# A change to a kernel

A Trainium2 kernel in Tile for eight cores. Each change is traced through the code before it is run; then its result is given, and at the end why.

## The inputs

From the reference program:

~~~python
D_MODEL = 1024
BATCH = 1
SEQ = 256
DEPTH = 2
MIX_A = 512
SGU_GROUPS = 4
SGU_DG = MIX_A // SGU_GROUPS
CHUNK = 128
N_Q_HEADS = 8
N_KV_HEADS = 2
HEAD_DIM = 64
GQ = N_Q_HEADS // N_KV_HEADS
MIX_B = N_Q_HEADS * HEAD_DIM
MIX_WIDTH = MIX_A + MIX_B
WINDOW = 128
BLOCK = 128
N_BUCKETS = 32
MAX_DISTANCE = 128
D_FF = 2816
IN_COLS = 2 * MIX_A + MIX_B + 2 * N_KV_HEADS * HEAD_DIM
EPS = 1e-6
NEG_INF = -1e30
kernel_name = "hybrid_sgu_swa_macaron_encoder"
_drawn_inputs = setup_float32
def setup_float32(seed: int = 0) -> dict:
    key = jax.random.key(0)
    ks = jax.random.split(key, 20)
    f = jnp.float32
    nrm = lambda k, shape, scale: jax.random.normal(k, shape, f) * scale
    gain = lambda k, shape: 1.0 + 0.05 * jax.random.normal(k, shape, f)
    return {
        "x": jax.random.normal(ks[0], (BATCH, SEQ, D_MODEL), f),
        "ffn1_norm": gain(ks[1], (DEPTH, D_MODEL)),
        "ffn1_w_in": nrm(ks[2], (DEPTH, D_MODEL, 2 * D_FF), D_MODEL ** -0.5),
        "ffn1_w_out": nrm(ks[3], (DEPTH, D_FF, D_MODEL), D_FF ** -0.5),
        "mix_norm": gain(ks[4], (DEPTH, D_MODEL)),
        "w_mix_in": nrm(ks[5], (DEPTH, D_MODEL, IN_COLS), D_MODEL ** -0.5),
        "sgu_norm": gain(ks[6], (DEPTH, MIX_A)),
        "sgu_w": nrm(ks[7], (DEPTH, SGU_GROUPS, CHUNK, CHUNK), 0.5 * CHUNK ** -0.5),
        "sgu_b": gain(ks[8], (DEPTH, SGU_GROUPS, CHUNK)),
        "q_norm": gain(ks[9], (DEPTH, HEAD_DIM)),
        "k_norm": gain(ks[10], (DEPTH, HEAD_DIM)),
        "sink": nrm(ks[11], (DEPTH, N_Q_HEADS), 0.5),
        "rel_bias": nrm(ks[12], (N_BUCKETS, N_Q_HEADS), 0.5),
        "w_mix_out": nrm(ks[13], (DEPTH, MIX_WIDTH, D_MODEL), MIX_WIDTH ** -0.5),
        "ffn2_norm": gain(ks[14], (DEPTH, D_MODEL)),
        "ffn2_w_in": nrm(ks[15], (DEPTH, D_MODEL, 2 * D_FF), D_MODEL ** -0.5),
        "ffn2_w_out": nrm(ks[16], (DEPTH, D_FF, D_MODEL), D_FF ** -0.5),
    }
def setup_float32(seed=0):
    import zlib
    import numpy as np
    out = dict(_drawn_inputs(seed))
    spreads = {}
    factors = {'sgu_norm': 3.929, 'q_norm': 8.0, 'k_norm': 8.0, 'sink': 8.0}
    for name, (base, spread) in spreads.items():
        noise = np.random.default_rng([zlib.crc32(name.encode()), seed]).standard_normal(out[name].shape)
        drawn = base * np.exp(spread * noise) if base else spread * noise
        out[name] = __import__('jax').numpy.asarray(drawn.astype(out[name].dtype))
    for name, factor in factors.items():
        out[name] = (out[name] * factor).astype(out[name].dtype)
    return out
def setup_inputs():
    return {k: jnp.asarray(v).astype(jnp.bfloat16) for k, v in setup_float32(0).items()}
~~~

## The kernel

This version passes the check below.

~~~python
import math
import ml_dtypes
import numpy as np
from concourse import mybir
import concourse.bass as bass
BF = mybir.dt.bfloat16
HF = mybir.dt.float16
F32 = mybir.dt.float32
A = mybir.AluOpType
AF = mybir.ActivationFunctionType
AX = mybir.AxisListType
ET = mybir.EngineType
G8 = [list(range(8))]
ALL = ("core_a", "core_b", "hbm")
D = 1024
EPS = 1e-6
GC = math.sqrt(2.0 / math.pi)
EHI = float(ml_dtypes.bfloat16(EPS / D))
ELO = float(ml_dtypes.bfloat16(EPS / D - EHI))
FF = ((1, 0), (2, 0), (1, 1), (2, 1))
def input_shard_spec():
    return {
        "ffn1_w_out": (None, ALL, None),
        "w_mix_out": (None, None, ALL),
        "mix_norm": (None, ALL),
        "ffn2_norm": (None, ALL),
        "sgu_norm": (None, ALL),
        "sgu_w": (None, ("core_a", "core_b"), None, None),
        "sgu_b": (None, ("core_a", "core_b"), None),
        "sink": (None, ALL),
        "rel_bias": (None, ALL),
    }
def _bucket(rel):
    nb, max_dist = 16, 128
    ret = (rel > 0).astype(np.int32) * nb
    n = np.abs(rel)
    me = nb // 2
    large = me + (np.log(np.maximum(n, 1).astype(np.float32) / me) / math.log(max_dist / me) * (nb - me)).astype(np.int32)
    large = np.minimum(large, nb - 1)
    return ret + np.where(n < me, n, large).astype(np.int32)
def _consts():
    c = np.zeros((33, 512), np.float32)
    t = np.arange(512) - 255
    b = _bucket(t)
    ok = np.abs(t) <= 128
    for i in range(512):
        c[b[i] if ok[i] else 32, i] = 1.0
    return c.astype(ml_dtypes.bfloat16)
def kernel(tc, ins, outs):
    nc = tc.nc
    PE, V, S, P = nc.tensor, nc.vector, nc.scalar, nc.gpsimd
    x, out = ins["x"], outs[0]
    const_d = nc.inline_tensor(_consts(), name="k_consts")
    vskew = nc.dram_tensor("vskew", [128, 512], BF, kind="Internal")
    with (
        tc.sbuf_pool(name="wp", bufs=1) as wp,
        tc.sbuf_pool(name="rp", bufs=1) as rp,
        tc.sbuf_pool(name="sb", bufs=1) as sb,
        tc.sbuf_pool(name="sb2", bufs=2) as sb2,
        tc.psum_pool(name="ps", bufs=1) as ps,
    ):
        pid = nc.sync.partition_id()
        ra = {s: [rp.tile([128, 8, 128], HF, name=f"ra{s}{h}") for h in range(2)] for s in (0, 2, 3)}
        rcs = {s: [rp.tile([64, 8, 128], HF, name=f"rcs{s}{h}") for h in range(2)] for s in (1, 4)}
        rca = {s: [rp.tile([64, 8, 128], HF, name=f"rca{s}{h}") for h in range(2)] for s in (1, 4)}
        rh = [[rp.tile([(128, 128, 96)[k], 8, 128], HF, name=f"rh{k}{h}") for h in range(2)] for k in range(3)]
        rg = [[rp.tile([128, 8, 128], HF if s < 5 else BF, name=f"rg{s}{h}") for h in range(2)] for s in range(6)]
        rs = [[rp.tile([8, 128], BF, name=f"rs{s}{h}") for h in range(2)] for s in range(5)]
        shared = [t[:] for grp in (*ra.values(), *rcs.values(), *rca.values(), *rh, *rg, *rs) for t in grp]
        cst = wp.tile([33, 512], BF, name="cst")
        ident = wp.tile([128, 128], BF, name="ident")
        identh = wp.tile([128, 128], HF, name="identh")
        idhalf = wp.tile([128, 128], HF, name="idhalf")
        identf = wp.tile([128, 128], F32, name="identf")
        ident2 = wp.tile([128, 128], F32, name="ident2")
        ones = wp.tile([128, 128], BF, name="ones")
        onesh = wp.tile([128, 64], HF, name="onesh")
        blk = wp.tile([128, 128], BF, name="blk")
        ehi = wp.tile([8, 128], BF, name="ehi")
        elo = wp.tile([8, 128], BF, name="elo")
        eps1 = wp.tile([128, 1], F32, name="eps1")
        eps2 = wp.tile([128, 1], F32, name="eps2")
        xa = [wp.tile([128, 1024], BF, name=f"xa{h}") for h in range(2)]
        xo = [wp.tile([128, 128], BF, name=f"xo{h}") for h in range(2)]
        grow = wp.tile([13, 128], BF, name="grow")
        gcol = wp.tile([128, 13], F32, name="gcol")
        wg, wu, wo = {}, {}, {}
        for f, l in FF:
            wg[f, l] = wp.tile([128, 8, 352], BF, name=f"wg{f}{l}")
            wu[f, l] = wp.tile([128, 8, 352], BF, name=f"wu{f}{l}")
            wo[f, l] = wp.tile([128, 3, 1024] if (f, l) != (2, 1) else [128, 3, 8, 128], BF, name=f"wo{f}{l}")
        wm = [wp.tile([128, 8, 384], BF, name=f"wm{l}") for l in range(2)]
        wmo = [wp.tile([64, 2, 8, 128], BF, name=f"wmo{l}") for l in range(2)]
        wsn = wp.tile([128, 2, 128], BF, name="wsn")
        wsT = [wp.tile([128, 128], BF, name=f"wsT{l}") for l in range(2)]
        brow = wp.tile([1, 2, 128], BF, name="brow")
        gqr = wp.tile([2, 64], BF, name="gqr")
        gkr = wp.tile([2, 64], BF, name="gkr")
        gqk2 = wp.tile([2, 2, 64], F32, name="gqk2")
        gqkc = wp.tile([128, 2], F32, name="gqkc")
        gs = wp.tile([128, 2, 64], BF, name="gs")
        snk = wp.tile([128, 2], BF, name="snk")
        relc = wp.tile([33, 1], BF, name="relc")
        bias = [[wp.tile([128, 258], BF, name=f"bias{l}{h}") for h in range(2)] for l in range(2)]
        vb16 = wp.tile([128, 512], BF, name="vb16")
        wz = vb16
        zz = [wp.tile([128, 256], HF, name=f"zz{h}") for h in range(2)]
        mk = wp.tile([1, 1], F32, name="mk")
        wq = []
        def pbank(shape, dt, name, tag):
            n = 2048 // (4 if dt == F32 else 2)
            t = ps.tile([128, n], dt, name=name, tag=tag)
            v = t[0 : shape[0], 0 : math.prod(shape[1:])]
            return v if len(shape) == 2 else v.rearrange("p (a b) -> p a b", b=shape[2])
        def dep(a, b):
            tc.add_manual_dep(a.ins, b.ins.name, mybir.DependencyInfo(mybir.DependencyClass.Sync, mybir.DependencyReason.DATA), reason="pace")
        def release(us, inst=None):
            while wq and us >= wq[0][0] - 0.05:
                c, fn = wq.pop(0)
                us -= c
                i = fn()
                if inst is not None:
                    dep(i, inst)
        def ld_in(f, l):
            w = ins[f"ffn{f}_w_in"][l, :, :]
            def one(t, o, c):
                return 1.08, lambda: nc.sync.dma_start(out=t[f, l][:, 4 * c : 4 * c + 4, :], in_=w[512 * c : 512 * c + 512, bass.ds(pid * 352 + o, 352)].rearrange("(r p) c -> p r c", p=128))
            wq.extend([one(wg, 0, 0), one(wg, 0, 1), one(wu, 2816, 0), one(wu, 2816, 1)])
        def ld_out(f, l):
            w = ins[f"ffn{f}_w_out"][l, :, :]
            t = wo[f, l]
            for k in range(3):
                n = (128, 128, 96)[k]
                if (f, l) == (2, 1):
                    s = w[:, bass.ds(pid * 128, 128)].rearrange("(r q) d -> r q d", q=352)[:, 128 * k : 128 * k + n, :].rearrange("r p d -> p r d")
                    for c in range(2):
                        wq.append((0.73, lambda s=s, n=n, k=k, c=c: nc.sync.dma_start(out=t[0:n, k, 4 * c : 4 * c + 4, :], in_=s[:, 4 * c : 4 * c + 4, :])))
                else:
                    s = w[128 * k : 128 * k + n, :] if f == 1 else w[bass.ds(pid * 352 + 128 * k, n), :]
                    wq.append((0.75, lambda s=s, n=n, k=k: nc.sync.dma_start(out=t[0:n, k, :], in_=s)))
        def ld_mix(l):
            w = ins["w_mix_in"][l, :, :]
            offs = [1024 + 64 * pid, 1536 + 64 * (pid // 4), 64 * pid, 512 + 64 * pid, 576 + 64 * pid - 128 * (pid % 2), 1664 + 64 * (pid // 4)]
            def one(i, o):
                return 0.73, lambda: nc.sync.dma_start(out=wm[l][:, :, 64 * i : 64 * i + 64], in_=w[:, bass.ds(o, 64)].rearrange("(r p) c -> p r c", p=128))
            wq.extend(one(i, o) for i, o in enumerate(offs))
            v = ins["w_mix_out"][l, :, :]
            for i in range(2):
                wq.append((0.73, lambda i=i: nc.sync.dma_start(out=wmo[l][:, i, :, :], in_=v[512 * i : 512 * i + 512, :].rearrange("(r p) d -> p r d", p=64))))
        with tc.manual_schedule(engines={ET.PE, ET.DVE, ET.Activation, ET.Pool, ET.SP}):
            ld_in(1, 0)
            ld_out(1, 0)
            ld_mix(0)
            for f, l in ((2, 0), (1, 1)):
                ld_in(f, l)
                ld_out(f, l)
            ld_mix(1)
            ld_in(2, 1)
            ld_out(2, 1)
            S.dma_start(out=xa[0][:], in_=x[0, 0:128, :])
            S.dma_start(out=grow[0:8, :], in_=ins["ffn1_norm"][0, :].rearrange("(s p) -> s p", p=128))
            S.preload_act_table_set("natural_log_exp_and_others")
            release(1.08)
            nc.sync.dma_start(out=xa[1][:], in_=x[0, 128:256, :])
            release(3.3)
            release(2.3)
            for h in range(2):
                nc.sync.dma_start(out=xo[h][:], in_=x[0, 128 * h : 128 * h + 128, bass.ds(pid * 128, 128)])
            nc.sync.dma_start(out=grow[8:9, :], in_=ins["ffn1_norm"][1:2, bass.ds(pid * 128, 128)])
            nc.sync.dma_start(out=wsn[:], in_=ins["sgu_w"][:, 0, :, :].rearrange("l p q -> p l q"))
            P.memset(identf[:], 0.0)
            P.affine_select(out=identf[:], in_=identf[:], compare_op=A.not_equal, fill=1.0, base=0, pattern=[[-1, 128]], channel_multiplier=1)
            P.dma_start(out=cst[:], in_=const_d[:, :])
            P.dma_start(out=relc[0:32, :], in_=ins["rel_bias"][:, :])
            P.dma_start(out=grow[9:11, :], in_=ins["mix_norm"][:, :])
            P.dma_start(out=grow[11:13, :], in_=ins["ffn2_norm"][:, :])
            P.dma_start(out=gqr[:], in_=ins["q_norm"][:, :])
            P.dma_start(out=gkr[:], in_=ins["k_norm"][:, :])
            V.memset(wz[:], 0.0)
            V.memset(ones[:], 1.0)
            V.memset(onesh[:], 1.0)
            V.memset(eps1[:], EPS)
            V.memset(eps2[:], EPS * EPS)
            V.memset(relc[32:33, :], -1.0e30)
            V.tensor_copy(ident[:], identf[:])
            V.memset(blk[:], 0.0)
            V.memset(blk[0:64, 0:64], 1.0 / 64)
            V.memset(blk[64:128, 64:128], 1.0 / 64)
            V.memset(ehi[:], EHI)
            V.memset(elo[:], ELO)
            for h in range(2):
                V.memset(zz[h][:, 128:256], 0.0)
            V.tensor_copy(identh[:], identf[:])
            P.tensor_scalar(out=ident2[:], in0=identf[:], scalar1=2.0, scalar2=None, op0=A.mult)
            V.tensor_scalar(out=idhalf[:], in0=identf[:], scalar1=0.5, scalar2=None, op0=A.mult)
            with tc.collective(replica_groups=G8, shared_outs=shared, sems=len(shared)) as cc:
                sem_i = [0]
                def xchg(dst, src, **kw):
                    s = cc.sems[sem_i[0]]
                    sem_i[0] += 1
                    inc = cc.remote_dma_broadcast_einops(dst, src, remote_sem=s, **kw)
                    cc.wait_inc(s, inc, acquire=[dst])
                def a2a(dst, src):
                    xchg(dst[:], src[:], rearrange="R p S f -> S p R f")
                def mark():
                    return P.memset(mk[:], 0.0)
                def ag(dst, src, pat="R p f -> S p R f"):
                    xchg(dst[:], src[:], repeat=pat)
                xin, rows, ss0 = [None, None], [None, None], [None, None]
                xold, xg = [None, None], [None, None]
                xin0 = [wp.tile([128, 8, 128], HF, name=f"xin0{h}") for h in range(2)]
                def init_half(h):
                    pts = [pbank([128, 4, 128], BF, name=f"pt{h}{c}", tag=(("o0", "o1"), ("t", "u2"))[h][c]) for c in range(2)]
                    if h == 0:
                        pgc = pbank([128, 8], BF, name="pgc", tag="st")
                        PE.transpose(pgc[:], grow[0:8, :], ident[0:8, 0:8])
                        V.tensor_copy(gcol[:, 0:8], pgc[:])
                    for r in range(8):
                        PE.transpose(pts[r // 4][:, r % 4, :], xa[h][:, 128 * r : 128 * r + 128], ident[:])
                    sq = sb.tile([128, 1024], BF, name="sq0", tag=f"po{h}")
                    ss0[h] = sb.tile([128, 1], F32, name="ss0", tag=f"ss0{h}")
                    S.activation(sq[:], xa[h][:], AF.Square, accum_out=ss0[h][:])
                    for c in range(2):
                        V.tensor_tensor(out=xin0[h][:, 4 * c : 4 * c + 4, :], in0=pts[c][:], in1=gcol[:, 4 * c : 4 * c + 4].unsqueeze(2).to_broadcast([128, 4, 128]), op=A.mult)
                    xin[h] = xin0[h]
                pend = [[], []]
                def warm(tag, n, c=512):
                    t = pbank([128, 512], F32, name="warm", tag=tag)
                    for _ in range(n):
                        PE.matmul(t[:, 0:c], ident[:], wz[:, 0:c], start=True, stop=True)
                NEXT = {9: 11, 11: 8, 8: 10, 10: 12}
                def flush(h, n=9):
                    for _ in range(n):
                        if pend[h]:
                            pend[h].pop(0)()
                def bc_mm(h, o):
                    if rows[h] is None:
                        PE.matmul(o, ss0[h][:].to_broadcast([128, 128]), identf[:], start=True, stop=True)
                    else:
                        PE.matmul(o, ones[0:8, :], rows[h][:], start=True, stop=True)
                def rstd1(src, name, scale, eps):
                    t = sb.tile([128, src.shape[-1]], F32, name="ln" + name, tag="ln" + name)
                    S.activation(t[:], src, AF.Ln, scale=scale, bias=eps[:])
                    return t
                def rstd2(o, t):
                    S.activation(o, t[:], AF.Exp, scale=-0.5)
                def rstd(o, src, name, scale, eps):
                    rstd2(o, rstd1(src, name, scale, eps))
                def ffn_norm(h):
                    pbc = pbank([128, 128], F32, name="pbc", tag="st")
                    bc_mm(h, pbc[:])
                    ibc = sb2.tile([128, 128], HF, name="ibc", tag=f"ibc{h}")
                    rstd(ibc[:], pbc[:], "bc", 1.0 / D, eps1)
                    return ibc
                def ffn_in(h, f, l, mid=lambda n: None, ibc=None, send=None):
                    xi, g_w, u_w = xin[h], wg[f, l], wu[f, l]
                    cols = [(0, 128), (128, 256), (256, 352)]
                    pg = pbank([128, 2, 128], F32, name="pg", tag="g")
                    pg2 = pbank([96, 128], F32, name="pg2", tag="t")
                    pu0 = pbank([128, 128], F32, name="pu0", tag="u" if send else "o1")
                    pu1 = pbank([128, 128], F32, name="pu1", tag="red" if send else "u")
                    pu2 = pbank([96, 128], F32, name="pu2", tag="u2")
                    def mm(o, w, c, rr=range(8)):
                        for r in rr:
                            PE.matmul(o, w[:, r, c[0] : c[1]], xi[:, r, :], start=(r == 0), stop=(r == 7))
                    pgs = (pg[:, 0, :], pg[:, 1, :], pg2[:])
                    pus = (pu0[:], pu1[:], pu2[:])
                    mm(pg[:, 0, :], g_w, cols[0])
                    if late:
                        flush(1 - h, 1)
                        ibc = ffn_norm(h)
                        late.pop()
                        flush(1 - h, 2)
                    mm(pg[:, 1, :], g_w, cols[1], range(4))
                    if ibc is None:
                        ibc = ffn_norm(h)
                    mm(pg[:, 1, :], g_w, cols[1], range(4, 8))
                    mm(pg2[:], g_w, cols[2])
                    if len(pend[1 - h]) == 1:
                        flush(1 - h)
                    mm(pu0[:], u_w, cols[0])
                    mm(pu1[:], u_w, cols[1])
                    if len(pend[1 - h]) == 4:
                        flush(1 - h, 1)
                    mm(pu2[:], u_w, cols[2])
                    return chain(pgs, pus, ibc, mid, send)()
                def chain(pgs, pus, ibc, mid=None, send=None):
                    gg = sb2.tile([128, 3, 128], HF, name="gg", tag="gg")
                    ee = sb.tile([128, 3, 128], F32, name="ee", tag="ee")
                    sl = sb2.tile([128, 3, 128], HF, name="sl", tag="sl")
                    uu = sb.tile([128, 3, 128], HF, name="uu", tag="uu")
                    hh = sb2.tile([128, 3, 128], HF, name="hh", tag="hh")
                    rn = (128, 128, 96)
                    def at(t, i):
                        return t[0 : rn[i], i, :]
                    def e(i):
                        S.activation(at(ee, i), at(gg, i), AF.Exp, scale=-1.0)
                    def n(i):
                        S.activation(at(ee, i), at(ee, i), AF.Ln, bias=1.0)
                    def g(i):
                        S.activation(at(sl, i), at(ee, i), AF.Exp, scale=-1.0)
                    def u(i):
                        V.tensor_tensor(out=at(uu, i), in0=pus[i], in1=ibc[0 : rn[i], :], op=A.mult)
                    def w(i):
                        V.tensor_tensor(out=at(sl, i), in0=at(sl, i), in1=at(gg, i), op=A.mult)
                    def o(i):
                        V.tensor_tensor(out=at(hh, i), in0=at(sl, i), in1=at(uu, i), op=A.mult)
                        if send:
                            send(i, at(hh, i))
                    for i in range(3):
                        V.tensor_tensor(out=at(gg, i), in0=pgs[i], in1=ibc[0 : rn[i], :], op=A.mult)
                    for fn, i in ((e, 0), (e, 1), (n, 0), (n, 1), (g, 0), (g, 1), (e, 2), (n, 2), (g, 2)):
                        fn(i)
                    def second():
                        for fn, i in ((w, 0), (w, 1), (w, 2), (u, 0), (o, 0), (u, 1), (o, 1), (u, 2), (o, 2)) if mid is None else ((u, 0), (u, 1), (w, 0), (w, 1), (o, 0), (mid, 3), (o, 1), (u, 2), (w, 2), (mid, 2), (o, 2)):
                            fn(i)
                        return hh
                    return second
                def ffn_out(h, f, l, st, mid):
                    hh = hhs[h]
                    w = wo[f, l]
                    o0 = pbank([128, 4, 128], F32, name="o0", tag="o0")
                    o1 = pbank([128, 4, 128], F32, name="o1", tag="o1")
                    for k in range(3):
                        n = (128, 128, 96)[k]
                        for d in range(8):
                            if d == 4:
                                mid(k)
                            o = (o0, o1)[d // 4]
                            PE.matmul(o[:, d % 4, :], w[0:n, k, 128 * d : 128 * d + 128], hh[0:n, k, :], start=(k == 0 and d % 4 == 0), stop=(k == 2 and d % 4 == 3))
                    po = sb.tile([128, 8, 128], HF, name="po", tag=f"po{h}")
                    V.tensor_copy(po[:, 0:4, :], o0[:])
                    S.activation(po[:, 4:8, :], o1[:], AF.Copy)
                    a2a(ra[st][h], po)
                    release(2.0 if h and st in (0, 3) else 2.9, mark())
                def finish_half(h, st, red, gi):
                    xs = sb.tile([128, 128], HF, name="xs", tag=f"xs{h}")
                    V.scalar_tensor_tensor(out=xs[:], in0=red[:], scalar=gcol[:, gi : gi + 1], in1=xg[h][:], op0=A.mult, op1=A.add)
                    ag(rg[st][h], xs)
                    if (st, h) in ((2, 0), (2, 1), (3, 0)):
                        release(0.75, mark())
                def next_x(h, red):
                    xn = sb2.tile([128, 128], F32, name="xn", tag=f"xold{h}")
                    V.tensor_tensor(out=xn[:], in0=red[:], in1=xold[h][:], op=A.add)
                    sq = sb.tile([128, 128], BF, name="sq", tag=f"sq{h}")
                    S.activation(sq[:], xn[:], AF.Square)
                    xold[h] = xn
                    return sq
                def stats(h, st, sq, gi):
                    xn = xold[h]
                    prow = pbank([1, 128], F32, name="prow", tag="st")
                    PE.matmul(prow[:], ones[:, 0:1], sq[:], start=True, stop=True)
                    row = sb.tile([1, 128], BF, name="row", tag=f"row{h}")
                    S.activation(row[:], prow[:], AF.Copy)
                    ag(rs[st][h], row, "R p f -> S (R p) f")
                    if h == 1 and st in (0, 1, 3, 4):
                        release(4.8 if st in (0, 3) else 3.8, mark())
                    if h == 0 and st in (1, 4):
                        release(1.1, mark())
                    if gi != 12:
                        ng = NEXT[gi]
                        xg[h] = sb2.tile([128, 128], F32, name="xgn", tag=f"xg{h}")
                        P.tensor_scalar(out=xg[h][:], in0=xn[:], scalar1=gcol[:, ng : ng + 1], scalar2=None, op0=A.mult)
                    xin[h], rows[h] = rg[st][h], rs[st][h]
                def reduce_to_next(h, st, gi):
                    box = []
                    def part1():
                        red = pbank([128, 128], F32, name="red", tag="red")
                        for s in range(8):
                            PE.matmul(red[:], idhalf[:], ra[st][h][:, s, :], start=(s == 0), stop=(s == 7))
                        box.append(red)
                    return [part1, lambda: finish_half(h, st, box[0], gi), lambda: box.append(next_x(h, box[0])), lambda: stats(h, st, box[1], gi)]
                hhs = [None, None]
                late = []
                def do_first(f, l, st, gi):
                    cols = [(0, 128), (128, 256), (256, 352)]
                    bank, ibc, ch = {}, [None, None], [None, None]
                    for h in range(2):
                        for t in range(2):
                            bank[h, t] = None
                    def view(h, t):
                        return [bank[h, t][0 : c[1] - c[0], k, :] for k, c in enumerate(cols)]
                    def part(h, t, c):
                        w = (wg, wu)[t][f, l]
                        if c == 0:
                            bank[h, t] = pbank([128, 3, 128], F32, name=f"f{h}{t}", tag=("g", "u", "t")[2 * h + t])
                        v = view(h, t)
                        for k in (0, 2, 1):
                            for r in range(4 * c, 4 * c + 4):
                                PE.matmul(v[k], w[:, r, cols[k][0] : cols[k][1]], xin[h][:, r, :], start=(k == 0 and r == 0), stop=(k == 1 and r == 7))
                    def first(h):
                        ch[h] = chain(view(h, 0), view(h, 1), ibc[h])
                    part(0, 0, 0)
                    init_half(1)
                    ibc[0] = ffn_norm(0)
                    part(0, 0, 1)
                    part(1, 0, 0)
                    part(0, 1, 0)
                    first(0)
                    setup_res()
                    part(0, 1, 1)
                    hhs[0] = ch[0]()
                    part(1, 0, 1)
                    ibc[1] = ffn_norm(1)
                    pu = [pbank([c[1] - c[0], 128], F32, name="pu", tag=t) for c, t in zip(cols, ("g", "u", "u2"))]
                    ch[1] = chain(view(1, 0), [p[:] for p in pu], ibc[1])
                    ffn_out(0, f, l, st, lambda k: None)
                    for p, c in zip(pu, cols):
                        for r in range(8):
                            PE.matmul(p[:], wu[f, l][:, r, c[0] : c[1]], xin[1][:, r, :], start=(r == 0), stop=(r == 7))
                    pend[0] = reduce_to_next(0, st, gi)
                    hhs[1] = ch[1]()
                    rest_a()
                    rest_b()
                    ffn_out(1, f, l, st, lambda k: None)
                    setup_g()
                    pend[1] = reduce_to_next(1, st, gi)
                def do_ffn(f, l, st, gi):
                    for h in range(2):
                        flush(h)
                        hhs[h] = ffn_in(h, f, l, lambda n: flush(1 - h, 1) if len(pend[1 - h]) == n else None)
                        ffn_out(h, f, l, st, lambda k: flush(1 - h) if k == 2 else None)
                        pend[h] = reduce_to_next(h, st, gi)
                def do_last():
                    f, l, st = 2, 1, 5
                    w = wo[f, l]
                    fin = [None, None]
                    bcs = [None, None]
                    for h in range(2):
                        flush(h)
                        if bcs[h] is None:
                            bcs[h] = ffn_norm(h) if h else None
                        ffn_in(h, f, l, ibc=bcs[h], send=lambda i, t, h=h: xchg(rh[i][h][:], t, repeat="R p f -> S p R f"))
                        if h == 0:
                            bcs[1] = ffn_norm(1)
                        fin[h] = pbank([128, 128], F32, name="fin", tag=("o0", "o1")[h])
                        PE.matmul(fin[h][:], xold[h][:], ident2[:], start=True, stop=False)
                    for h in range(2):
                        red = fin[h]
                        for k in range(3):
                            for r in range(8):
                                PE.matmul(red[:], rh[k][h][:, r, :], w[0 : (128, 128, 96)[k], k, r, :], start=False, stop=(k == 2 and r == 7))
                        xs = sb.tile([128, 128], BF, name="xsf", tag=f"xsf{h}")
                        ev = V.tensor_scalar(out=xs[:], in0=red[:], scalar1=0.5, scalar2=None, op0=A.mult)
                        ag(rg[st][h], xs)
                    for h in range(2):
                        i = nc.sync.dma_start(out=out[0, 128 * h : 128 * h + 128, :], in_=rg[st][h][:].rearrange("p a b -> p (a b)"))
                        if h == 0:
                            dep(i, ev)
                def do_mix(l, st, gi):
                    pqk, pz, pzu, pss, sm, sqk, qkT, vbt, iv, ibc, pexp, den, psc, red = ([None] * 2 for _ in range(14))
                    tt, sg, yy, rv = ([None] * 2 for _ in range(4))
                    V_ = (128, slice(0, 128))
                    U_ = (64, slice(128, 256))
                    VU = (128, slice(0, 256))
                    def head_mm(h, i):
                        if i:
                            bc_mm(h, sm[h][:, 0:128])
                        else:
                            PE.matmul(sm[h][:, 128:129], rows[h][:], ones[0:8, 0:1], start=True, stop=True)
                    lns = [[None, None], [None, None]]
                    def head_ln(h, i):
                        c = (slice(128, 129), slice(0, 128))[i]
                        lns[h][i] = rstd1(sm[h][:, c], ("iv", "bc")[i] + str(h), 1.0 / D, eps1)
                    def head_ex(h, i):
                        if i:
                            ibc[h] = sb.tile([128, 128], HF, name="ibcm", tag=f"ibc{h}")
                            rstd2(ibc[h][:], lns[h][1])
                        else:
                            iv[h] = sb.tile([128, 1], F32, name="iv", tag=f"iv{h}")
                            rstd2(iv[h][:], lns[h][0])
                    def pqk_mm(h):
                        pqk[h] = pbank([128, 128], F32, name="pqk", tag=("g", "u")[h])
                        pz[h] = pbank([128, 192], F32, name="pz", tag=("u2", "t")[h])
                        pzu[h] = pbank([64, 128], F32, name="pzu", tag=("t", "u2")[h])
                        sm[h] = pbank([128, 132], F32, name="sm", tag=("o0", "o1")[h])
                        pss[h] = pbank([128, 128], F32, name="pss", tag=("o1", "o0")[h])
                        for r in range(8):
                            PE.matmul(pqk[h][:, 0:128], wm[l][:, r, 0:128], xin[h][:, r, :], start=(r == 0), stop=(r == 7))
                        sqk[h] = sb.tile([128, 128], BF, name="sqk", tag=f"sqk{h}")
                        S.activation(sqk[h][:], pqk[h][:, 0:128], AF.Square)
                    def pss_mm(h, i):
                        q = pss[h]
                        if i:
                            PE.matmul(q[:], blk[:], sqk[h][:], start=False, stop=True)
                        else:
                            PE.matmul(q[:], ehi[:], rows[h][:], start=True, stop=False)
                            PE.matmul(q[:], elo[:], rows[h][:], start=False, stop=False)
                    def pz_mm(h, c):
                        for r in range(4 * c, 4 * c + 4):
                            PE.matmul(pz[h][:, 0:192], xin[h][:, r, :], wm[l][:, r, 192:384], start=(r == 0), stop=(r == 7))
                    def pzu_mm(h, c):
                        for r in range(4 * c, 4 * c + 4):
                            PE.matmul(pzu[h][:], wm[l][:, r, 128:192], xin[h][:, r, :], start=(r == 0), stop=(r == 7))
                    rqk = [None, None]
                    nms = [None, None]
                    def nrm(h):
                        rqk[h] = sb.tile([128, 128], F32, name="rqk", tag=f"rqk{h}")
                        rstd(rqk[h][:], pss[h][:], f"qk{h}", 1.0, eps2)
                    def qk(h):
                        qkT[h] = sb.tile([64, 2, 128], HF, name="qkT", tag=f"qkT{h}")
                        V.scalar_tensor_tensor(out=qkT[h][:, 1, :], in0=pqk[h][64:128, 0:128], scalar=gqkc[64:128, l : l + 1], in1=rqk[h][64:128, :], op0=A.mult, op1=A.mult)
                        V.tensor_tensor(out=qkT[h][:, 0, :], in0=pqk[h][0:64, 0:128], in1=rqk[h][0:64, :], op=A.mult)
                    def zv(h):
                        V.tensor_scalar(out=zz[h][:, 0:128], in0=pz[h][:, 0:128], scalar1=iv[h][:], scalar2=None, op0=A.mult)
                        tt[h] = sb.tile([128, 256], F32, name="z2", tag=f"z2{h}")
                        sg[h] = sb.tile([128, 256], HF, name="sg", tag=f"sg{h}")
                        yy[h] = sb.tile([128, 256], HF, name="y", tag=f"y{h}")
                    def zu(h):
                        V.tensor_tensor(out=zz[h][0:64, 128:256], in0=pzu[h][:], in1=ibc[h][0:64, :], op=A.mult)
                    def vb(h):
                        vbt[h] = sb.tile([128, 64], HF, name="vbt", tag=f"vbt{h}")
                        S.activation(vbt[h][:], pz[h][:, 128:192], AF.Copy, scale=iv[h][:])
                    def z2(h, p):
                        n, c = p
                        S.activation(tt[h][0:n, c], zz[h][0:n, c], AF.Square, scale=math.sqrt(0.044715))
                    def z3(h, p, E=V):
                        n, c = p
                        E.scalar_tensor_tensor(out=tt[h][0:n, c], in0=tt[h][0:n, c], scalar=1.0, in1=zz[h][0:n, c], op0=A.add, op1=A.mult)
                    def e1(h, p):
                        n, c = p
                        S.activation(tt[h][0:n, c], tt[h][0:n, c], AF.Exp, scale=-2.0 * GC)
                    def e2(h, p):
                        n, c = p
                        S.activation(tt[h][0:n, c], tt[h][0:n, c], AF.Ln, bias=1.0)
                    def e3(h, p):
                        n, c = p
                        S.activation(sg[h][0:n, c], tt[h][0:n, c], AF.Exp, scale=-1.0)
                    def gl(h, p, E=V):
                        n, c = p
                        E.tensor_tensor(out=yy[h][0:n, c], in0=sg[h][0:n, c], in1=zz[h][0:n, c], op=A.mult)
                    ssvs, vns = [None] * 2, [None] * 2
                    def ssv(h):
                        y = yy[h]
                        ssvs[h] = sb.tile([128, 1], F32, name="ssv", tag=f"ssv{h}")
                        junk = sb.tile([128, 128], BF, name="junk", tag="junk")
                        V.scalar_tensor_tensor(out=junk[:], in0=y[:, 0:128], scalar=1.0, in1=y[:, 0:128], op0=A.mult, op1=A.mult, accum_out=ssvs[h][:])
                    def rvs(h):
                        rv[h] = sb.tile([128, 1], F32, name="rv", tag=f"rv{h}")
                        rstd2(rv[h][:], rstd1(ssvs[h][:], f"rv{h}", 1.0 / 128, eps1))
                    def vn(h):
                        vns[h] = sb.tile([128, 64], HF, name="vn", tag=f"vn{h}")
                        V.scalar_tensor_tensor(out=vns[h][:], in0=yy[h][:, 0:64], scalar=rv[h][:], in1=gs[:, l, :], op0=A.mult, op1=A.mult)
                    psgs = [None] * 2
                    def gate_b(h):
                        psg = psgs[h] = pbank([64, 128], F32, name="psg", tag="st")
                        PE.matmul(psg[:], ones[0:1, 0:64], brow[:, l, :], start=True, stop=False)
                    def gate_w(h):
                        PE.matmul(psgs[h][:], vns[h][:], wsT[l][:], start=False, stop=True)
                    def gate2(h):
                        cs = sb.tile([64, 128], HF, name="cs", tag=f"cs{h}")
                        V.tensor_tensor(out=cs[:], in0=psgs[h][:], in1=yy[h][0:64, 128:256], op=A.mult)
                        ag(rcs[st][h], cs)
                    def att_b(h):
                        psc[h] = pbank([128, 257], F32, name="psc", tag=("red", "g")[h])
                        PE.matmul(psc[h][:], ident[:], bias[l][h][:, 0:257], start=True, stop=False)
                    def scores(h, bs):
                        for b in bs:
                            PE.matmul(psc[h][:, 128 * b : 128 * b + 128], qkT[h][:, 0, :], qkT[b][:, 1, :], start=False, stop=(b == 1))
                    def att_m(h):
                        nm = nms[h] = sb.tile([128, 1], F32, name="nm", tag=f"nm{h}")
                        V.tensor_reduce(out=nm[:], in_=psc[h][:], axis=AX.X, op=A.min)
                    def att_e(h):
                        nm = nms[h]
                        pexp[h] = sb.tile([128, 257], HF, name="pexp", tag=f"pexp{h}")
                        den[h] = sb.tile([128, 1], F32, name="den", tag=f"den{h}")
                        S.activation(pexp[h][:], psc[h][:], AF.Exp, bias=nm[:], scale=-1.0, accum_out=den[h][:])
                    rdens = [None, None]
                    rb, pdg, ppT, pT, pao = [None] * 2, [None] * 2, [None] * 2, [None] * 2, [None] * 2
                    def att_x(h):
                        ppT[h] = pbank([128, 2, 128], HF, name="ppT", tag=("t", "u")[h])
                        for b in range(2):
                            PE.transpose(ppT[h][:, b, :], pexp[h][:, 128 * b : 128 * b + 128], identh[:])
                    def att_t(h):
                        pT[h] = sb.tile([128, 2, 128], HF, name="pT", tag=f"pT{h}")
                        V.tensor_copy(pT[h][:], ppT[h][:])
                    def att_r(h):
                        rden = rdens[h] = sb.tile([128, 1], F32, name="rden", tag=f"rden{h}")
                        V.reciprocal(rden[:], den[h][:])
                    def att_d(h):
                        rden = rdens[h]
                        pdg[h] = sb.tile([128, 128], HF, name="pdg", tag=f"pdg{h}")
                        V.tensor_scalar(out=pdg[h][:], in0=identh[:], scalar1=rden[:], scalar2=None, op0=A.mult)
                    def att_b2(h):
                        pr = pbank([64, 128], F32, name="pr", tag=("red", "g")[h])
                        PE.matmul(pr[:], onesh[:], pdg[h][:], start=True, stop=True)
                        rb[h] = sb.tile([64, 128], HF, name="rb", tag=f"rb{h}")
                        S.activation(rb[h][:], pr[:], AF.Copy)
                    def att_p(h):
                        pao[h] = pbank([64, 128], F32, name="pao", tag=("o0", "o1")[h])
                        for b in range(2):
                            PE.matmul(pao[h][:], vbt[b][:], pT[h][:, b, :], start=(b == 0), stop=(b == 1))
                    def att_o(h):
                        ca = sb.tile([64, 128], HF, name="ca", tag=f"ca{h}")
                        V.tensor_tensor(out=ca[:], in0=pao[h][:], in1=rb[h][:], op=A.mult)
                        ag(rca[st][h], ca)
                        if h:
                            release(0.75, mark())
                    def mout(h, i):
                        if red[h] is None:
                            red[h] = pbank([128, 128], F32, name="redm", tag=("red", "o1")[h])
                            first = True
                        else:
                            first = False
                        src = (rcs, rca)[i][st][h]
                        for r in range(8):
                            PE.matmul(red[h][:], wmo[l][:, i, r, :], src[:, r, :], start=(first and r == 0), stop=(not first and r == 7))
                    def tail(h):
                        box = []
                        return [lambda: finish_half(h, st, red[h], gi), lambda: box.append(next_x(h, red[h])), lambda: stats(h, st, box[0], gi)]
                    flush(0)
                    if not l:
                        rest_c()
                        warm("g", 3)
                        flush(1, 3)
                    pqk_mm(0)
                    pz_mm(0, 0)
                    head_mm(0, 0)
                    head_ln(0, 0)
                    pss_mm(0, 0)
                    pss_mm(0, 1)
                    nrm(0)
                    head_mm(0, 1)
                    pz_mm(0, 1)
                    head_ex(0, 0)
                    head_ln(0, 1)
                    head_ex(0, 1)
                    if l:
                        flush(1, 3)
                    qk(0)
                    zv(0)
                    pzu_mm(0, 0)
                    pzu_mm(0, 1)
                    flush(1)
                    zu(0)
                    vb(0)
                    z2(0, VU)
                    z3(0, VU)
                    e1(0, VU)
                    att_b(0)
                    att_b(1)
                    scores(0, [0])
                    warm("st", 1)
                    pqk_mm(1)
                    head_mm(1, 0)
                    head_ln(1, 0)
                    e2(0, VU)
                    pss_mm(1, 0)
                    warm("st", 1)
                    pss_mm(1, 1)
                    nrm(1)
                    head_mm(1, 1)
                    head_ex(1, 0)
                    e3(0, VU)
                    head_ln(1, 1)
                    head_ex(1, 1)
                    pz_mm(1, 0)
                    pz_mm(1, 1)
                    qk(1)
                    scores(0, [1])
                    scores(1, [0, 1])
                    pzu_mm(1, 0)
                    pzu_mm(1, 1)
                    gl(0, VU)
                    att_m(0)
                    vb(1)
                    att_e(0)
                    ssv(0)
                    zv(1)
                    z2(1, V_)
                    rvs(0)
                    att_m(1)
                    att_e(1)
                    gate_b(0)
                    warm("o0", 1)
                    att_x(0)
                    warm("o0", 1)
                    att_r(0)
                    att_d(0)
                    att_b2(0)
                    att_t(0)
                    vn(0)
                    z3(1, V_)
                    e1(1, V_)
                    att_p(0)
                    att_x(1)
                    gate_w(0)
                    warm("o1", 3)
                    att_o(0)
                    att_r(1)
                    zu(1)
                    gate2(0)
                    att_d(1)
                    att_t(1)
                    e2(1, V_)
                    e3(1, V_)
                    att_b2(1)
                    att_p(1)
                    gate_b(1)
                    gl(1, V_)
                    z2(1, U_)
                    ssv(1)
                    att_o(1)
                    rvs(1)
                    z3(1, U_)
                    e1(1, U_)
                    vn(1)
                    e2(1, U_)
                    e3(1, U_)
                    warm("u2", 2, 128)
                    mout(0, 1)
                    mout(0, 0)
                    pend[0] = tail(0)
                    flush(0, 2)
                    mout(1, 1)
                    gate_w(1)
                    gl(1, U_)
                    gate2(1)
                    warm("u2", 2)
                    flush(0)
                    warm("u2", 2)
                    pend[1] = [lambda: mout(1, 0)] + tail(1)
                    late.append(1)
                def setup_res():
                    pv = pbank([128, 512], F32, name="pv", tag="red")
                    PE.matmul(pv[:], relc[:].to_broadcast([33, 128]), cst[:], start=True, stop=True)
                    S.activation(vb16[:], pv[:], AF.Copy, scale=-1.0)
                def setup_g():
                    for i in range(2):
                        V.scalar_tensor_tensor(out=gqk2[:, i, :], in0=gqr[:], scalar=-0.125, in1=gkr[:], op0=A.mult, op1=A.mult)
                def rest_a():
                    px = pbank([128, 528], BF, name="px", tag="red")
                    PE.transpose(px[:, 512:525], grow[:], ident[0:13, 0:13])
                    for h in range(2):
                        PE.transpose(px[:, 128 * h : 128 * h + 128], xo[h][:], ident[:])
                    V.tensor_copy(gcol[:, 8:13], px[:, 520:525])
                    for h in range(2):
                        xold[h] = sb2.tile([128, 128], F32, name=f"xold{h}", tag=f"xold{h}")
                        V.tensor_copy(xold[h][:], px[:, 128 * h : 128 * h + 128])
                    P.dma_start(out=vskew[:, :], in_=vb16[:])
                def rest_b():
                    for h in range(2):
                        xg[h] = sb2.tile([128, 128], F32, name=f"xg{h}", tag=f"xg{h}")
                        P.tensor_scalar(out=xg[h][:], in0=xold[h][:], scalar1=gcol[:, 9:10], scalar2=None, op0=A.mult)
                    for l in range(2):
                        for h in range(2):
                            P.tensor_scalar(out=bias[l][h][:, 256:257], in0=snk[:, l : l + 1], scalar1=-1.0, scalar2=None, op0=A.mult)
                    for h in range(2):
                        nc.sync.dma_start(out=bias[0][h][:, 0:256], in_=bass.AP(vskew, 255 - 128 * h, [[511, 128], [1, 256]]))
                def rest_c():
                    px = pbank([128, 256], BF, name="px2", tag="u2")
                    for l in range(2):
                        PE.transpose(px[:, 128 * l : 128 * l + 128], wsn[:, l, :], ident[:])
                    pq = pbank([128, 2], F32, name="pq", tag="t")
                    PE.transpose(pq[:], gqk2[:].rearrange("l a b -> l (a b)"), identf[0:2, 0:2])
                    V.tensor_copy(gqkc[:], pq[:])
                    for l in range(2):
                        V.tensor_copy(wsT[l][:], px[:, 128 * l : 128 * l + 128])
                warm("red", 4)
                init_half(0)
                P.dma_start(out=brow[:], in_=ins["sgu_b"][:, 0, :].unsqueeze(0))
                P.dma_start(out=snk[:], in_=ins["sink"].rearrange("l o -> o l").partition_broadcast(128).rearrange("p o l -> p (o l)"))
                warm("red", 1)
                release(2.25)
                nc.sync.dma_start(out=gs[:], in_=ins["sgu_norm"][:, :].partition_broadcast(128))
                do_first(1, 0, 0, 9)
                do_mix(0, 1, 11)
                for h in range(2):
                    P.tensor_copy(bias[1][h][:, 0:256], bias[0][h][:, 0:256])
                do_ffn(2, 0, 2, 8)
                do_ffn(1, 1, 3, 10)
                do_mix(1, 4, 12)
                do_last()
~~~

## The check

Each version is built for the chip and then run in the instruction-level simulator with its race detector on. The run must end, and the outputs must be finite and agree with the reference within bounds. A version can fail by a data race, a semaphore race, a deadlock, NaN or inf, wrong values, a read of memory that it has not written, or a refusal by the build. The simulator fills memory that was never written with NaN and refuses most reads of bytes that still belong to an earlier tile. Tile gives a tile its slot at its first write; tiles of one tag take their slots in the order in which the code first writes them, while other ready work may be reordered; a deadlock over slots is found when the kernel is built.

## Change 1, to the kernel above

~~~diff
--- before.py
+++ after.py
@@ -284,7 +284,7 @@
                         flush(1 - h, 1)
                     mm(pu2[:], u_w, cols[2])
                     return chain(pgs, pus, ibc, mid, send)()
-                def chain(pgs, pus, ibc, mid=None, send=None):
+                def chain(pgs, pus, ibc, mid=None, send=None, hook=None):
                     gg = sb2.tile([128, 3, 128], HF, name="gg", tag="gg")
                     ee = sb.tile([128, 3, 128], F32, name="ee", tag="ee")
                     sl = sb2.tile([128, 3, 128], HF, name="sl", tag="sl")
@@ -311,12 +311,16 @@
                         V.tensor_tensor(out=at(gg, i), in0=pgs[i], in1=ibc[0 : rn[i], :], op=A.mult)
                     for fn, i in ((e, 0), (e, 1), (n, 0), (n, 1), (g, 0), (g, 1), (e, 2), (n, 2), (g, 2)):
                         fn(i)
+                        if hook and fn is e and i == 1:
+                            hook()
                     def second():
-                        for fn, i in ((w, 0), (w, 1), (w, 2), (u, 0), (o, 0), (u, 1), (o, 1), (u, 2), (o, 2)) if mid is None else ((u, 0), (u, 1), (w, 0), (w, 1), (o, 0), (mid, 3), (o, 1), (u, 2), (w, 2), (mid, 2), (o, 2)):
+                        for fn, i in ((w, 0), (w, 1), (u, 0), (w, 2), (o, 0), (u, 1), (o, 1), (u, 2), (o, 2)) if not hook else ((w, 0), (u, 0), (w, 1), (o, 0), (u, 1), (o, 1), (w, 2), (u, 2), (o, 2)) if mid is None else ((u, 0), (u, 1), (w, 0), (w, 1), (o, 0), (mid, 3), (o, 1), (u, 2), (w, 2), (mid, 2), (o, 2)):
                             fn(i)
                         return hh
                     return second
                 def ffn_out(h, f, l, st, mid):
+                    out_send(h, st, out_mm(h, f, l, mid))
+                def out_mm(h, f, l, mid):
                     hh = hhs[h]
                     w = wo[f, l]
                     o0 = pbank([128, 4, 128], F32, name="o0", tag="o0")
@@ -328,11 +332,14 @@
                                 mid(k)
                             o = (o0, o1)[d // 4]
                             PE.matmul(o[:, d % 4, :], w[0:n, k, 128 * d : 128 * d + 128], hh[0:n, k, :], start=(k == 0 and d % 4 == 0), stop=(k == 2 and d % 4 == 3))
-                    po = sb.tile([128, 8, 128], HF, name="po", tag=f"po{h}")
-                    V.tensor_copy(po[:, 0:4, :], o0[:])
-                    S.activation(po[:, 4:8, :], o1[:], AF.Copy)
+                    return o0, o1
+                def out_send(h, st, os, us=None, half=None):
+                    po = half or sb.tile([128, 8, 128], HF, name="po", tag=f"po{h}")
+                    V.tensor_copy(po[:, 0:4, :], os[0][:])
+                    if not half:
+                        S.activation(po[:, 4:8, :], os[1][:], AF.Copy)
                     a2a(ra[st][h], po)
-                    release(2.0 if h and st in (0, 3) else 2.9, mark())
+                    release(us or (2.0 if h and st == 3 else 2.9), mark())
                 def finish_half(h, st, red, gi):
                     xs = sb.tile([128, 128], HF, name="xs", tag=f"xs{h}")
                     V.scalar_tensor_tensor(out=xs[:], in0=red[:], scalar=gcol[:, gi : gi + 1], in1=xg[h][:], op0=A.mult, op1=A.add)
@@ -353,8 +360,10 @@
                     row = sb.tile([1, 128], BF, name="row", tag=f"row{h}")
                     S.activation(row[:], prow[:], AF.Copy)
                     ag(rs[st][h], row, "R p f -> S (R p) f")
+                    if h == 0 and st == 0:
+                        release(1.5, mark())
                     if h == 1 and st in (0, 1, 3, 4):
-                        release(4.8 if st in (0, 3) else 3.8, mark())
+                        release(5.3 if st == 0 else 4.8 if st in (0, 3) else 3.8, mark())
                     if h == 0 and st in (1, 4):
                         release(1.1, mark())
                     if gi != 12:
@@ -398,21 +407,23 @@
                     part(0, 1, 0)
                     first(0)
                     setup_res()
+                    ibc[1] = ffn_norm(1)
                     part(0, 1, 1)
                     hhs[0] = ch[0]()
                     part(1, 0, 1)
-                    ibc[1] = ffn_norm(1)
+                    os = out_mm(0, f, l, lambda k: None)
+                    po = sb.tile([128, 8, 128], HF, name="po", tag="po0")
                     pu = [pbank([c[1] - c[0], 128], F32, name="pu", tag=t) for c, t in zip(cols, ("g", "u", "u2"))]
-                    ch[1] = chain(view(1, 0), [p[:] for p in pu], ibc[1])
-                    ffn_out(0, f, l, st, lambda k: None)
+                    ch[1] = chain(view(1, 0), [p[:] for p in pu], ibc[1], hook=lambda: S.activation(po[:, 4:8, :], os[1][:], AF.Copy))
+                    out_send(0, st, os, 1.5, po)
+                    rest_a()
                     for p, c in zip(pu, cols):
                         for r in range(8):
                             PE.matmul(p[:], wu[f, l][:, r, c[0] : c[1]], xin[1][:, r, :], start=(r == 0), stop=(r == 7))
                     pend[0] = reduce_to_next(0, st, gi)
                     hhs[1] = ch[1]()
-                    rest_a()
                     rest_b()
-                    ffn_out(1, f, l, st, lambda k: None)
+                    out_send(1, st, out_mm(1, f, l, lambda k: None), 0.75)
                     setup_g()
                     pend[1] = reduce_to_next(1, st, gi)
                 def do_ffn(f, l, st, gi):
@@ -742,12 +753,12 @@
                     for h in range(2):
                         xg[h] = sb2.tile([128, 128], F32, name=f"xg{h}", tag=f"xg{h}")
                         P.tensor_scalar(out=xg[h][:], in0=xold[h][:], scalar1=gcol[:, 9:10], scalar2=None, op0=A.mult)
+                    for h in range(2):
+                        nc.sync.dma_start(out=bias[0][h][:, 0:256], in_=bass.AP(vskew, 255 - 128 * h, [[511, 128], [1, 256]]))
+                def rest_c():
                     for l in range(2):
                         for h in range(2):
-                            P.tensor_scalar(out=bias[l][h][:, 256:257], in0=snk[:, l : l + 1], scalar1=-1.0, scalar2=None, op0=A.mult)
-                    for h in range(2):
-                        nc.sync.dma_start(out=bias[0][h][:, 0:256], in_=bass.AP(vskew, 255 - 128 * h, [[511, 128], [1, 256]]))
-                def rest_c():
+                            V.tensor_scalar(out=bias[l][h][:, 256:257], in0=snk[:, l : l + 1], scalar1=-1.0, scalar2=None, op0=A.mult)
                     px = pbank([128, 256], BF, name="px2", tag="u2")
                     for l in range(2):
                         PE.transpose(px[:, 128 * l : 128 * l + 128], wsn[:, l, :], ident[:])
@@ -761,7 +772,7 @@
                 P.dma_start(out=brow[:], in_=ins["sgu_b"][:, 0, :].unsqueeze(0))
                 P.dma_start(out=snk[:], in_=ins["sink"].rearrange("l o -> o l").partition_broadcast(128).rearrange("p o l -> p (o l)"))
                 warm("red", 1)
-                release(2.25)
+                release(3.0)
                 nc.sync.dma_start(out=gs[:], in_=ins["sgu_norm"][:, :].partition_broadcast(128))
                 do_first(1, 0, 0, 9)
                 do_mix(0, 1, 11)
~~~

### Trace

1. The hunks in diff order.
 - `chain` gains `hook`, called after `e(1)`. The order list in `second()` becomes a nested conditional.
 - `ffn_out` splits into `out_mm` (banks `o0`, `o1`) and `out_send` (`po`, the a2a into `ra`, a release).
 - `stats` adds `release(1.5)` for h=0, st=0, and 4.8 becomes 5.3 for h=1, st=0.
 - `do_first` moves `ffn_norm(1)` (bank `st`), `out_mm(0)` and `rest_a` (bank `red`). It also makes `po` (tag `po0`) early and sets releases of 1.5 and 0.75.
 - Column 256 of `bias` moves from Pool in `rest_b` to Vector in `rest_c`.
 - The opening release goes from 2.25 to 3.0.

2. How does the conditional in `second()` parse? It reads `X if not hook else (Y if mid is None else Z)`. Only `ch[1]` passes a hook, with `mid` None, so it takes Y. Every `ffn_in` call passes a non-None `mid` and no hook, so it takes X, and Z with its `(mid, 3)` and `(mid, 2)` entries is never reached. X holds w, u and o for 0, 1, 2, each `w(i)` and `u(i)` before `o(i)`; so does Y.

3. Does losing the `mid` calls drop pending work?
 - In `do_ffn`, h=1, `pend[0]` has 4 entries. The line `if len(pend[1 - h]) == 4: flush(1 - h, 1)` runs `part1`, leaving 3.
 - Z would have run `finish_half` and `next_x`. They now wait for `lambda k: flush(1 - h) if k == 2 else None` in `out_mm`, which runs all three in order.
 - `do_first` passes `lambda k: None` and then leaves its lists to `do_mix`, where `flush(0)`, `flush(1, 3)` and `flush(1)` empty them.
 - In `do_last` and after a mix, `late` forces flushes of 1 and 2, then the length-1 test runs `stats`; `mid` did nothing there.
 So `xin` and `rows` are set before each use.

4. Can the late flush deadlock on slots? The `red` bank is held from `part1` until `next_x`. Between them PE writes `u2`, `o0`, `o1`, and no `red`. At k=2, d=4 Vector has `o(2)` before the `finish_half` op, and PE's `prow` needs only `sq`, which follows `xn`. `prow` goes to `st`, whose last reader is an earlier `Ln`. Bank `o1` at k=0 needs `u(0)` to have read `pu0`, and X places that without any later PE work. Every dependence points backwards in program order.

5. Do the new release budgets issue each weight before its first reader? The queue numbers 1-4 for `wg/wu` (1,0), 5-7 for `wo` (1,0), 8-15 for mix 0, 16-22 for (2,0), 23-29 for (1,1), 30-37 for mix 1, 38-47 for (2,1).
 - 1.08, 3.3 and 2.3 issue 1, 2-4 and 5-7.
 - 3.0 issues 8-11 (4 × 0.73 = 2.92). 1.5 issues 12-13. 0.75 issues 14. The `stats(0,0)` 1.5 issues 15, leaving 0.77 against 1.03.
 - Mix 0 reads `wm` (8-13) after `flush(0)`, and `wmo` (14-15) later still.
 - 5.3 issues 16-20; `att_o` 0.75 issues 21; `stats(0,1)` 1.1 issues 22. All come before `do_ffn(2,0)`.
 - 3.8 issues 23-25; 2.9 issues 26-28; `finish_half(0,2)` issues 29; 2.9 issues 30-33 (0.71 covers 0.68).
 - `finish_half(1,2)` issues 34; 2.9 issues 35-37, complete before mix 1. `finish_half(0,3)` issues nothing; 2.0 issues 38.
 - 4.8 issues 39-43; 0.75 issues 44; 1.1 issues 45; 3.8 issues 46-47 inside `do_last`, before its second loop reads `wo`.
 No weight tile is read before its DMA appears.

6. Bank order in `do_first`. `g`: `f00`, then `pu[0]`, whose writer follows chain 0's `gg` reads. `u`: `f01`, read by `ch[0]()`, then `pu[1]`. `u2`: `init_half(1)`, then `pu[2]`. `t`: `init_half(1)`, then `f10`, complete at `part(1, 0, 1)` before chain 1 reads it. `st`: `pgc`, `pbc` for h=0, `pbc` for h=1. The early `ffn_norm(1)` needs `ss0[1]` from `init_half(1)`, written already. `red`: `pv`, read by the `vb16` copy, then `px`, then `part1`'s `red`. The interleaving leaves each accumulation bank to itself, so a start flag, which by the Trainium skill's PSUM page clears bits over the bank and quadrants written, hits no other open group.

7. `po` for h=0: the tag `po0` earlier held `sq0`, 2048 bytes like `po`, with no reader after its own instruction. The hook writes columns 4-7 from `os[1]`; `out_send` writes 0-3 from `os[0]`, skips the second copy through `if not half`, and then sends. Is `half or` safe? `half` is a tile object with 128 rows, and nothing printed makes it falsy. Both halves are written before `a2a`. `o0` and `o1` are next written by `out_mm(1)`, after both reads.

8. Chain 1's `ee` and `uu` have one buffer. Chain 0's `second()` was emitted before chain 1 began, so its readers precede the new writes. The hook sits on ScalarE between `e(1)` and `n(0)`, needing only `out_mm(0)`, which needs `hhs[0]`, already emitted.

9. `rest_a` earlier: it reads `grow`, `xo`, `ident` and `vb16`, all written before. `px[:, 520:525]` gives `gcol[:, 8:13]`, and `rest_b` reads `gcol` column 9 and `xold` afterwards. The `vskew` write still precedes the SP loads of `bias[0]`. SP items 12-13 wait on a Pool mark that is emitted before the `vskew` DMA, so neither queue waits on the other in a ring.

10. Bias column 256: `snk` is loaded before `do_first`. Vector writes both layers in `rest_c`, run in mix 0 before `att_b`, which reads `0:257`. The DMA and the Pool copy touch only `0:256`. The operation is SBUF to SBUF with two immediates, legal on Vector.

11. Exchanges keep one semaphore each through `sem_i`, in an order identical on all cores; the set of calls is unchanged, so the count stays within `len(shared)`.

12. Weighing: the oddest change is the dead Z list, and `flush(1 - h) if k == 2` closes it. The riskiest new access is the split write of `po`, closed by both halves preceding `a2a(ra[st][h], po)`. No fault was followed to an end, so the forecast is that the version passes.

Verdict before the run: it passes the check (chance of passing: 90 in 100).

### Result

The version passed the check.

## Why change 1 passed

A near version read memory that it had not written, or went out of bounds:

~~~text
concourse.bass_interp.WorkerFailure: Worker process crashed during simulation: 1 (exit code 1), 2 (exit code 1), 3 (exit code 1), 4 (exit code 1), 5 (exit code 1), 6 (exit code 1), 7 (exit code 1), 8 (exit code 1)
Worker 1 raised RuntimeError: Attempt to read data for sbuf tensor wo11_180 (id: 75) accessed memory that's uninitialized
(The other workers' errors are in this exception's `raised`, and on stderr.)
~~~

From that version to this one:

~~~diff
--- before.py
+++ after.py
@@ -361,6 +361,8 @@
                     S.activation(row[:], prow[:], AF.Copy)
                     ag(rs[st][h], row, "R p f -> S (R p) f")
+                    if h == 0 and st == 0:
+                        release(1.5, mark())
                     if h == 1 and st in (0, 1, 3, 4):
-                        release(4.8 if st in (0, 3) else 3.8, mark())
+                        release(5.3 if st == 0 else 4.8 if st in (0, 3) else 3.8, mark())
                     if h == 0 and st in (1, 4):
                         release(1.1, mark())
~~~

It could most easily have broken in the weight queue. By the code, a `wo` piece gets its DMA only when some `release` budget reaches its entry, and that must come before the first matmul that reads it.

`do_first` now grants 1.5 and 0.75, so 14 entries are out when mix 0 starts. `release(1.5, mark())` issues entry 15, and 5.3 issues 16-20. After that 0.75 issues 21, 1.1 issues 22, 3.8 issues 23-25 and 2.9 issues 26-28. `finish_half(0,2)` then issues 29, the third piece of `wo[1,1]`, still inside `do_ffn(2, 0, 2, 8)`.

The near version lacks the 1.5 and grants 4.8, which issues 15-18. The 0.75 in `att_o` falls short of 1.03, 1.1 issues 19, 3.8 issues 20-23 and 2.9 issues 24-25. The 0.75 of `finish_half(0,2)` fails again, and 2.9 issues 26-28.

Entry 29 then waits for `finish_half(1,2)`. With the `(mid, 3)` list unreachable, that runs only in `flush(1 - h) if k == 2`, called at d = 4. The k = 2 matmuls for d = 0 to 3 come earlier in program order and read the unwritten piece. The message names `wo11_180`; by the count it was this piece, the only one of that tile not yet issued.

On a chip. No chip run of this version is shown, and a pass in the simulator leaves that open.

The trace in hindsight. The forecast was right. Step 5 decided it: its queue numbers and budgets recount correctly, including 0.77 against 1.03 and 0.71 against 0.68, and it places entry 29 before `wo[1,1]` is read. Step 3 is true about pending work; it does not remark that the unreachable list also delays the release inside `finish_half`, which is what leaves the near version's entry 29 too late. Step 10 has one false detail: the `tensor_scalar` takes one immediate, -1.0, since `scalar2=None`; its conclusion does not turn on that. Step 7's "nothing printed makes it falsy" rests on lines not printed, and the pass does not settle it: were `half` falsy, `out_send` would copy both halves into a new `po`. Step 11's count can be taken from the printed code: 42 exchanges against 42 entries in `shared`.

To carry over. When a change alters release budgets or moves a call that releases queued weight loads, replay the whole queue with its leftovers, which are discarded, and compare each piece's issue point with its first reader, down to the inner-loop trip at which the release runs.
